# A change to a kernel

A Trainium2 kernel in raw Bass. Each change is traced through the code before it is run; then its result is given, and at the end why.

## The inputs

From the reference program:

~~~python
D_MODEL = 1024
BATCH = 1
SEQ = 512
DEPTH = 2
GRID_W = 64
CTX_LEN = 256
ROPE_BASE = 10000.0
ALPHA = (2 * DEPTH) ** 0.25
BETA = (8 * DEPTH) ** -0.25
N_EVEN = (DEPTH + 1) // 2
N_ODD = DEPTH // 2
Q_BLOCK = 128
EPS = 1e-5
NEG = -1e30
H_MLA = 8
MLA_NOPE = 64
MLA_ROPE = 32
MLA_V = 64
MLA_Q_LORA = 384
MLA_KV_LORA = 256
H_RET = 4
RET_DK = 128
RET_DV = 128
RET_CHUNK = 128
AB_IN = MLA_Q_LORA + MLA_KV_LORA + MLA_ROPE + 2 * H_RET * RET_DK + 2 * H_RET * RET_DV
AB_MIX = H_MLA * MLA_V + H_RET * RET_DV
H_M = 8
M_DK = 64
M_DV = 128
M_CHUNK = 64
CONV_W = 3
M_IN = 2 * H_M * M_DK + 2 * H_M * M_DV + 4 * H_M
M_MIX = H_M * M_DV
D_FF = -(-8 * D_MODEL // (3 * 256)) * 256
kernel_name = 'hybrid_mla_retention_mlstm_dit'
_drawn_inputs = setup_inputs
def setup_inputs(seed: int = 0) -> dict:
    key = jax.random.key(seed)
    ks = jax.random.split(key, 24)
    f32 = jnp.float32
    D = D_MODEL
    def nrm(k, shape, s):
        return s * jax.random.normal(k, shape, f32)
    ret_base = jnp.log1p(-(2.0 ** (-5.0 - jnp.arange(H_RET, dtype=f32))))
    f_lin = jnp.linspace(3.0, 6.0, H_M, dtype=f32)
    zeros_h = jnp.zeros((H_M,), f32)
    gate_base = jnp.stack([zeros_h, f_lin, zeros_h, f_lin])
    return {
        'x': nrm(ks[0], (BATCH, SEQ, D), 1.0),
        'c': nrm(ks[1], (BATCH, D), 1.0),
        'ctx': nrm(ks[2], (BATCH, CTX_LEN, D), 1.0),
        'c_ctx': nrm(ks[3], (D,), 1.0),
        'mod_w': nrm(ks[4], (DEPTH, D, 6 * D), 0.5 * D ** -0.5),
        'mod_b': nrm(ks[5], (DEPTH, 6 * D), 0.02),
        'ln_g': 1.0 + nrm(ks[6], (DEPTH, 2, D), 0.02),
        'ln_b': nrm(ks[7], (DEPTH, 2, D), 0.02),
        'ffn_w_in': nrm(ks[8], (DEPTH, D, 2 * D_FF), D ** -0.5),
        'ffn_w_out': nrm(ks[9], (DEPTH, D_FF, D), BETA * D_FF ** -0.5),
        'ab_w_in': nrm(ks[10], (N_EVEN, D, AB_IN), D ** -0.5),
        'mla_q_norm': 1.0 + nrm(ks[11], (N_EVEN, MLA_Q_LORA), 0.02),
        'mla_w_uq': nrm(ks[12], (N_EVEN, MLA_Q_LORA, H_MLA * (MLA_NOPE + MLA_ROPE)), MLA_Q_LORA ** -0.5),
        'mla_kv_norm': 1.0 + nrm(ks[13], (N_EVEN, MLA_KV_LORA), 0.02),
        'mla_w_ukv': nrm(ks[14], (N_EVEN, MLA_KV_LORA, H_MLA * (MLA_NOPE + MLA_V)), MLA_KV_LORA ** -0.5),
        'ret_log_decay': ret_base * (1.0 + nrm(ks[15], (N_EVEN, 2, H_RET), 0.05)),
        'ab_w_out': nrm(ks[16], (N_EVEN, AB_MIX, D), BETA * AB_MIX ** -0.5),
        'm_w_in': nrm(ks[17], (N_ODD, D, M_IN), D ** -0.5),
        'm_conv_w': nrm(ks[18], (N_ODD, CONV_W, 2 * H_M * M_DK), CONV_W ** -0.5),
        'm_conv_b': nrm(ks[19], (N_ODD, 2 * H_M * M_DK), 0.02),
        'm_gate_b': gate_base[None] + nrm(ks[20], (N_ODD, 4, H_M), 0.1),
        'm_norm_g': 1.0 + nrm(ks[21], (N_ODD, M_MIX), 0.02),
        'm_w_out': nrm(ks[22], (N_ODD, M_MIX, D), BETA * M_MIX ** -0.5),
    }
def setup_inputs(seed=0):
    import zlib
    import numpy as np
    out = dict(_drawn_inputs(seed))
    spreads = {}
    factors = {'ctx': 3.534,
     'c_ctx': 2.898,
     'mod_b': 4.931,
     'mla_q_norm': 8.0,
     'mla_w_uq': 8.0,
     'mla_kv_norm': 8.0,
     'mla_w_ukv': 3.29,
     'ret_log_decay': 3.245,
     'm_conv_b': 8.0,
     'm_norm_g': 8.0}
    for name, (base, spread) in spreads.items():
        noise = np.random.default_rng([zlib.crc32(name.encode()), seed]).standard_normal(out[name].shape)
        drawn = base * np.exp(spread * noise) if base else spread * noise
        out[name] = __import__('jax').numpy.asarray(drawn.astype(out[name].dtype))
    for name, factor in factors.items():
        out[name] = (out[name] * factor).astype(out[name].dtype)
    return out
~~~

## The kernel

This version passes the check below. Parts that the changes do not touch are left out, as marked.

~~~python
from contextlib import ExitStack
import numpy as np
import concourse.bass as bass
from concourse import mybir
F32 = mybir.dt.float32
F32R = mybir.dt.float32r
ALU = mybir.AluOpType
ACT = mybir.ActivationFunctionType
AX = mybir.AxisListType
P = 128
D = 1024
KD = D // P
LAT, CTX = 512, 256
T = LAT + CTX
TT = T // P
LT = LAT // P
# ... lines 17 to 22 left out
DQ = NOPE + ROPE
# ... lines 24 to 26 left out
H_M, M_DK, M_DV = 8, 64, 128
# ... lines 28 to 31 left out
UNIT = 1024
# ... lines 33 to 42 left out
V_QN, V_KVN, V_CW, V_CB, V_NG = 80, 83, 85, 109, 117
# ... lines 44 to 78 left out
    for first in range(0, P, ROPE):
# ... lines 80 to 87 left out
def build(nc, x, c, ctx, c_ctx, mod_w, mod_b, ln_g, ln_b, ffn_w_in, ffn_w_out, ab_w_in, mla_q_norm, mla_w_uq,
# ... lines 89 to 98 left out
    def sem(name):
        return es.enter_context(nc.semaphore(name))
# ... lines 101 to 113 left out
    epsc = sb("epsc", [P, 1])
    onec = sb("onec", [P, 1])
    qc = again[:, 56:60].rearrange("p (f n) -> p f n", f=2)
# ... lines 117 to 119 left out
    _, nx, whi1 = under(("nx_pad", [P, 2 * LAT], F32), ("nx", [P, 2, LAT], F32R), ("whi1", [P, 2, UNIT], F32R))
    lnbuf = sb("lnbuf", [P, 6, T])
    lnm, lnr, s1, s2 = (lnbuf[:, i, :] for i in range(4))
# ... lines 123 to 168 left out
    _, wsp_out0 = under(("wsp_out0_pad", [P, 320], F32), ("wsp_out0", [P, 2, 2, UNIT], F32R))
# ... lines 170 to 185 left out
    oT_a, hb = under(("oT_a", [P, KD // 2, LAT], F32R), ("hb", [P, LT, D], F32))
    _, oT_c = under(("oT_c_pad", [P, KD // 2 * LAT], F32), ("oT_c", [P, 2, LAT], F32R))
    hT1 = sb("hT1", [P, KD, T], F32R, at=m1)
# ... lines 189 to 195 left out
    hlo1_raw = under(("hlo1_raw", [P, KD, T], F32))
# ... lines 197 to 208 left out
    cpad = sb("cpad", [P, 2, T + 4], at=ph)
    cacc = sb("cacc", [P, 2, T + 2], at=ph)
    li = sb("li", [P, 2, T], at=ph)
# ... lines 212 to 219 left out
    _, wsp_out1 = under(("wsp_out1_pad", [P, 816], F32), ("wsp_out1", [P, 2, 2, UNIT], F32R))
    mst = sb("mst", [P, LT * H_M, 6], at=ph)
    mmv = sb("mmv", [P, LT * H_M, 2], at=ph)
    mrs = sb("mrs", [P, LT * H_M], at=ph)
# ... lines 224 to 233 left out
    pe_, qs, stt_, mo = (pe_a, pe_b), (qs_a, qs_b), (st_a, st_b), (mo_a, mo_b)
# ... lines 235 to 269 left out
    N_FX, N_Q, MOD_PRE = 4, 2, 3
# ... lines 271 to 273 left out
    NB = {}
# ... lines 275 to 299 left out
    NT = (T, LAT)
# ... lines 301 to 309 left out
    def q_bank(f):
        return PS[(2, 3, 0, 1, 2, 0, 1, 2)[f]]
    def q_made(f):
        return FT[0] + N_FFN + f + 1 + TILE_CREDIT
    def view(slot, k):
        return ring[:, slot, :].rearrange("p (k n) -> p k n", k=k)
    landed = [sem(f"landed{i}") for i in range(RING)]
    consts_in, tabs_in, x_in, wq_in, wkv_in, gate_in = (sem(s) for s in ("consts_in", "tabs_in", "x_in", "wq_in", "wkv_in", "gate_in"))
    unit_done, mod_pre_in = sem("unit_done"), sem("mod_pre_in")
    zq_hi, zq_lo, zq_cols, late_q = sem("zq_hi"), sem("zq_lo"), sem("zq_cols"), sem("late_q")
    vec_T, vec_ev, scol_ok, xT_mm, xT_ev = (sem(s) for s in ("vec_T", "vec_ev", "scol_ok", "xT_mm", "xT_ev"))
    mod_row, mod_T = sem("mod_row"), sem("mod_T")
    mod_ev = sem("mod_ev")
    input_full, input_hi, input_lo, xa_done, gains_ok = (sem(s) for s in ("input_full", "input_hi", "input_lo", "xa_done", "gains_ok"))
    ln_sub, ln_subp = sem("ln_sub"), sem("ln_subp")
    ip_ev, sq_made, rms_mm, rms_ln, rms_ready, cq_norm = (sem(s) for s in ("ip_ev", "sq_made", "rms_mm", "rms_ln", "rms_ready", "cq_norm"))
    rope_mm, rope_ev, rope_done, rg_ready = (sem(s) for s in ("rope_mm", "rope_ev", "rope_done", "rg_ready"))
    strip_in, strip_exp = sem("strip_in"), sem("strip_exp")
    ret_s, ret_p, ret_o, ret_ev, ret_var, ret_rstd = (sem(s) for s in ("ret_s", "ret_p", "ret_o", "ret_ev", "ret_var", "ret_rstd"))
    mp_mm, mp_ev, mrope_mm, mrope_ev, mrope_done, qr_cp = (sem(s) for s in ("mp_mm", "mp_ev", "mrope_mm", "mrope_ev", "mrope_done", "qr_cp"))
    att_s, att_nmx, att_exp, att_t, att_tA, att_tB, att_o, att_n = (sem(s) for s in ("att_s", "att_nmx", "att_exp", "att_t", "att_tA", "att_tB", "att_o", "att_n"))
    oT_mm, oT_hi, oT_ev, z_ev = sem("oT_mm"), sem("oT_hi"), sem("oT_ev"), sem("z_ev")
    ln_sq, ln_sum1, ln_sum2, ln_mm, ln_mean, ln_var, ln_rstd, ln_norm, x_new = (sem(s) for s in ("ln_sq", "ln_sum1", "ln_sum2", "ln_mm", "ln_mean", "ln_var", "ln_rstd", "ln_norm", "x_new"))
    z_hi, z_lo, z_cols, late_gate = (sem(s) for s in ("z_hi", "z_lo", "z_cols", "late_gate"))
    hi_made, lo_made, ffn_tile, silu_done, h_done, uhi_done, ulo_done = (sem(s) for s in ("hi_made", "lo_made", "ffn_tile", "silu_done", "h_done", "uhi_done", "ulo_done"))
    kr_hi, qk_hi, qk_lo, att_r, att_p = (sem(s) for s in ("kr_hi", "qk_hi", "qk_lo", "att_r", "att_p"))
    gate_hi, gate_lo, gate_zero = (sem(s) for s in ("gate_hi", "gate_lo", "gate_zero"))
    gate_mm, gate_ev, f_ev, conv_done, silu_ev, vg_ev, pad_ok = (sem(s) for s in ("gate_mm", "gate_ev", "f_ev", "conv_done", "silu_ev", "vg_ev", "pad_ok"))
# ... lines 338 to 343 stand in the diff
    b_in, zg_made, mg_made, zc_dve, zc_pool, fin_rstd = (sem(s) for s in ("b_in", "zg_made", "mg_made", "zc_dve", "zc_pool", "fin_rstd"))
    fin_scaled, fin_pool, fin_dve = sem("fin_scaled"), sem("fin_pool"), sem("fin_dve")
    dve_step, act_step, pool_step = sem("dve_step"), sem("act_step"), sem("pool_step")
    F_COLS = [0, P, 2 * P, 3 * P, 4 * P, C_KR] + [C_RQ + P * i for i in range(4)] + [C_RK + P * i for i in range(4)]
    NF = len(F_COLS)
    RET_TILES = [(j, 0) for j in range(TT)] + [(j, 1) for j in range(LT, TT)]
# ... lines 350 to 354 left out
    NP = H_M // 2
# ... lines 356 to 363 left out
    M_SCALE, R_SCALE, A_SCALE = M_DK ** -0.5, RET_D ** -0.5, DQ ** -0.5
# ... lines 365 to 387 left out
    NORM_ENDS = (2, 4, 6, 8)
# ... lines 389 to 391 left out
    def _(sp):
# ... lines 393 to 398 left out
        def mod_units(l, g, first=0):
# ... lines 400 to 443 left out
        def ffn_units(l):
            first = NB[f"ffn{l}"]
# ... lines 446 to 497 left out
        for by, t, q in FIN_OUT:
            made[by] += 1
            sp.wait_ge(fin_dve if by == "d" else fin_pool, made[by])
            cols = slice(512 * q, 512 * (q + 1))
# ... lines 502 to 504 left out
    def _(pe):
# ... lines 506 to 512 left out
        def mod_rows(l, g, pair, first=0, end=KD):
# ... lines 514 to 520 left out
        def mod_rows_stacked(l, g, bank, first=0, end=KD):
# ... lines 522 to 577 left out
        def feature_chunk(f, ks):
            hi = DQ if f == 5 else P
            split_unit("in0", f)
            for k in ks:
                if f < 2:
                    pe.wait_ge(input_lo, k + 1)
                w_hi, w_lo = (wsp_in0[:, a, f % 2, k * P:k * P + hi] for a in range(2))
# ... lines 585 to 614 left out
        def token_major(stage, i0, banks, wsp, h_hi, h_lo, ready, between=()):
            for q in range(4):
                i = i0 + q
                split_unit(stage, i)
                for k in (2 * q, 2 * q + 1):
                    w_hi, w_lo = (wsp[a][:, i % 2, 512 * (k % 2):512 * (k % 2) + 512] for a in range(2))
                    for t, b in banks:
                        if k == 0:
                            ready(b)
                        cols = slice(t * P, (t + 1) * P)
# ... lines 625 to 778 left out
            for t in range(NT[l] // P):
                mm = pe.transpose(oT_bank(l, c)[:, t * P:(t + 1) * P], source(c, t), ident)
            mm.then_inc(oT_mm, 1)
        def m_source(c, t):
            return mo[c // 4][:, t, c % 4 * P:(c % 4 + 1) * P]
        def out_projection(l, source, h_lo, wsp):
# ... lines 785 to 792 stand in the diff
            for m in range(KD):
                if m < 4:
                    pe.wait_ge(oT_ev, KD * l + (5 + m if l == 0 else 2 * m + 1))
                else:
                    pe.wait_ge(z_ev, ZB[l] + m - 3)
                split_unit(f"out{l}", m)
                for k in range(KD):
                    if m == 0:
                        pe.wait_ge(oT_ev, KD * l + k + 1)
                    w_hi, w_lo = (wsp[:, a, m % 2, k * P:(k + 1) * P] for a in range(2))
                    mm = project(op_pair(m), w_hi, w_lo, out_hi(l, k), h_lo[:, k, :], k == 0, k == KD - 1, SEGS[l])
                mm.then_inc(unit_done, 1)
        def ln_sums(i):
            l = i // 2
            for q, (src, ready, count) in enumerate(((s1, ln_sum1, i + 1), (s2, ln_sum2, KD * (i + 1)))):
                pe.wait_ge(ready, count)
                for a, b, _ in SEGS[l]:
                    mm = pe.matmul(ln_pairs(i)[q][:, a:b], ones, src[:, a:b], start=True, stop=True)
                mm.then_inc(ln_mm, 1)
        def ffn(l):
            U, J = FB[l], JB[l]
            z0 = ZB[l] + KD
            for third, (j0, nj) in enumerate(THIRDS):
                def tile(s, k, hi, lo, last):
                    return project(PS[s], w_part(s, 0)[:, k * P:(k + 1) * P], w_part(s, 1)[:, k * P:(k + 1) * P], hi, lo, k == 0, last, SEGS[l])
                def late_tile(s, k):
                    ws = slice(k * P, (k + 1) * P)
# ... lines 820 to 823 left out
                if third == 0:
                    pe.wait_ge(z_cols, l + 1)
                    for s in range(4):
# ... lines 827 to 835 left out
                        mm.then_inc(ffn_tile, 1)
# ... lines 837 to 839 left out
                    for k in range(KD + 1):
                        if k < KD:
                            pe.wait_ge(input_lo, KD * (2 * l + 1) + k + 1)
                        for s, ks in ((0, k), (1, k - 1)):
                            if 0 <= ks < KD:
# ... lines 845 to 847 left out
                                if ks == KD - 1:
                                    mm.then_inc(ffn_tile, 1)
                    pe.wait_ge(h_done, J + 2 + H_CREDIT)
                    for s in (2, 3):
# ... lines 852 to 854 left out
                        mm.then_inc(ffn_tile, 1)
                with pe.Fori(0 if third else 2, nj // 2) as it:
                    for s in range(4):
# ... lines 858 to 864 left out
                        mm.then_inc(ffn_tile, 1)
                U += 2 * nj
                with pe.Fori(0, 2) as it:
                    for s in range(4):
# ... lines 869 to 876 left out
                        mm.then_inc(ffn_tile, 1)
# ... lines 878 to 880 left out
        out_projection(0, lambda c, t: rg[:, t, (c - 4) * P:(c - 3) * P],
                       hx[:, 1], wsp_out0)
        ffn(0)
        pe.wait_ge(zq_cols, 1)
        pe.wait_ge(z_ev, ZB[1] - 1)
        for f in range(N_Q):
            pe.wait_ge(lo_made, FB[0] + N_FFN + f + 1)
# ... lines 888 to 901 stand in the diff
        pe.wait_ge(mod_pre_in, 16 * MOD_PRE)
        for k in range(MOD_PRE):
            for b in range(4):
                pe.matmul(rows2[32 * b:32 * b + 2, :], s_kv[:, k, :], mod_pre[:, k, 256 * b:256 * (b + 1)], start=(k == 0), stop=False)
        mod_rows_stacked(1, 2, rows2, MOD_PRE, KD - 1)
        def m_chunk(f, k):
            w_hi, w_lo = (w_part(f, a)[:, k * P:(k + 1) * P] if f < N_FX else (whi1, wlo1)[a][:, f % 2, k * P:(k + 1) * P] for a in range(2))
            return project(q_bank(f), w_hi, w_lo, hT1[:, k, :], hlo1[:, k, :], k == 0, k == KD - 1,
                           ALL_SEGS if f >= 4 else ALL_SEGS[:1])
        rest = [(1, 2, rows2, KD - 1)] + [(1, 3, rows3, k) for k in range(KD)]
        for k in range(KD + LAG):
            if k < KD:
                pe.wait_ge(input_lo, 2 * KD + k + 1)
            for f, kf in ((2, k), (3, k - LAG)):
                if 0 <= kf < KD:
# ... lines 917 to 919 left out
                    if kf == KD - 1:
                        mm.then_inc(ffn_tile, 1)
# ... lines 922 to 925 left out
        pe.wait_ge(late_q, 2)
# ... lines 927 to 930 left out
        for f in range(4, 8):
# ... lines 932 to 936 left out
            if f >= 5:
                pe.wait_ge(f_ev, f - 2)
# ... lines 939 to 943 left out
        token_major("in1", 8, [(t, t) for t in range(TT)], *in1_parts, lambda b: pe.wait_ge(f_ev, (6, 7, 8)[b // 2]))
# ... lines 945 to 993 left out
        def m_scores(p):
            pe.wait_ge(mexp, 4 * p + 4)
            for c in range(LT):
                for b in range(2):
                    rows, cols = slice(M_DK * b, M_DK * (b + 1)), slice(c * P, (c + 1) * P)
# ... lines 999 to 1013 left out
        def m_values(i):
# ... lines 1015 to 1021 left out
            cols = slice(c * P, (c + 1) * P)
# ... lines 1023 to 1035 left out
            mm.then_inc(m_o, 1)
# ... lines 1037 to 1039 left out
        for p in range(1, NP + 1):
# ... lines 1041 to 1055 left out
            if p == NP:
                for c in range(4):
                    if c % 2 == 0:
                        pe.wait_ge(mn_done, c // 2 + 1)
# ... lines 1060 to 1085 left out
    def _(act):
        steps = 0
        def step(ins):
            nonlocal steps
            steps += 1
            ins.then_inc(act_step, 1)
            act.wait_ge(act_step, steps)
# ... lines 1093 to 1096 left out
        for src, at, nr in rows:
# ... lines 1098 to 1104 left out
        act.activation(scol[:, :], vcol[:, V_C:V_C + 16], ACT.Silu).then_inc(scol_ok, 1)
        def split_high(stage, i, w_hi, width=UNIT):
            n = NB[stage] + i
            act.wait_ge(landed[n % RING], 16 * (n // RING + 1))
            if i >= (N_FX + 2 if stage == "in1" else 2):
                act.wait_ge(unit_done, UB[stage] + i - 1)
# ... lines 1111 to 1117 stand in the diff
                    ins = act.activation(raw[:, k, a:b], xT[:, k, a:b], ACT.Identity, bias=bias(k, v), scale=scale(k, v))
                ins.then_inc(input_full, 1)
                act.wait_ge(input_full, KD * i + k + 1)
                if i == 2 and k == 0:
                    act.wait_ge(ffn_tile, q_made(N_Q - 1))
                act.activation(hi[:, k, 0:b], raw[:, k, 0:b], ACT.Copy).then_inc(input_hi, 1)
                if split_after is None:
                    split(k)
                elif k in split_after:
                    split(split_after.index(k))
        act.wait_ge(mod_ev, MOD_AT[0, 1])
        next_input(0, hx[:, 0], hx_raw[:, 1], lambda k, v: modc[:, 0, 1, k, v:v + 1], lambda k, v: modc[:, 0, 0, k, v:v + 1],
                   xT_ev, 0,
                   lambda i: split_high("in0", i, wsp_in0[:, 0]))
        def strips(h):
            b, lgf, lgb = h % 2, h, H_RET + h
            act.wait_ge(strip_in, 2 * h + 1)
            act.activation(strip[:, b, 0:REL_W], strip[:, b, 0:REL_W], ACT.Exp, scale=lgc[:, 0, lgf:lgf + 1])
            act.activation(strip[:, b, REL_W:], rel[:, 0:S2_W], ACT.Exp, scale=lgc[:, 0, lgf:lgf + 1], bias=lgc[:, 2, lgf:lgf + 1])
            act.activation(stripb, stripb, ACT.Exp, scale=lgc[:, 1, lgb:lgb + 1]).then_inc(strip_exp, 1)
        def strips_end(h):
            lgb = H_RET + h
            act.wait_ge(strip_in, 2 * h + 2)
            act.activation(stripb[:, 0:S2_W], rel[:, 0:S2_W], ACT.Exp, scale=lgc[:, 1, lgb:lgb + 1],
                           bias=lgc[:, 3, lgb:lgb + 1]).then_inc(strip_exp, 1)
        def inverse_rms(i, k):
            act.wait_ge(rms_mm, i + 1)
            act.activation(rms[:, i, :], PS[3][:, 0:T], ACT.Ln, scale=1.0 / (k * P), bias=epsc[:, :]).then_inc(rms_ln, 1)
            act.wait_ge(rms_ln, i + 1)
            act.activation(rms[:, i, :], rms[:, i, :], ACT.Exp, scale=-0.5).then_inc(rms_ready, 1)
        act.wait_ge(eps_ok, 1)
        for f in range(NF):
# ... lines 1150 to 1160 left out
            act.activation(dst, src, ACT.Copy).then_inc(ip_ev, 1)
# ... lines 1162 to 1170 left out
        for i in range(3):
            act.activation(rv[:, 2 * i:2 * i + 2, :], PS[i][:, :].rearrange("p (t d) -> p t d", t=2), ACT.Copy).then_inc(ip_ev, 1)
# ... lines 1173 to 1193 left out
        def att_high(h):
            ks_, qs_ = kss[h % 2], qss[h % 2]
            act.wait_ge(qr_cp, h + 1)
            if h < 2:
                act.activation(ks_[NOPE:DQ, 0, :], krope[NOPE:DQ, :], ACT.Copy).then_inc(kr_hi, 1)
# ... lines 1199 to 1201 left out
            act.activation(qs_[0:DQ, 0, :], qh[0:DQ, h, :], ACT.Copy).then_inc(qk_hi, 1)
        for m, (kind, i) in enumerate(MLA):
            if m == 3:
                act.wait_ge(ret_var, 1)
                step(act.activation(rrs[:, :], rmv[:, :, 1], ACT.Ln, bias=epsc[:, :]))
                act.activation(rrs[:, :], rrs[:, :], ACT.Exp, scale=-0.5).then_inc(ret_rstd, 1)
# ... lines 1208 to 1213 left out
            else:
                dst, scale = (qh, A_SCALE) if kind == "q_nope" else (kh, 1.0)
# ... lines 1216 to 1227 left out
        def att_copy(it):
# ... lines 1229 to 1233 left out
            act.activation(dst, PS[2][:, 0:LAT].rearrange("p (j q) -> p j q", q=P), ACT.Copy).then_inc(att_tA, 1)
# ... lines 1235 to 1248 left out
        def layer_norm(i):
            l, nt = i // 2, NT[i // 2]
            act.activation(lnr[:, 0:1], epsc[:, :], ACT.Ln)
            act.wait_ge(ln_mm, 2 * i + 1)
            sums = ln_pairs(i)[0][:, 0:nt]
            act.activation(lnm[:, 0:nt], sums, ACT.Copy, scale=1.0 / D)
            act.activation(s1[:, 0:nt], sums, ACT.Square, scale=1.0 / D).then_inc(ln_mean, 1)
# ... lines 1256 to 1262 stand in the diff
        def late_high(l, m):
            act.wait_ge(z_ev, ZB[l] + m + 1)
            for a, b, v in SEGS[l]:
                ins = act.activation(zhi[:, m, a:b], xT[:, m, a:b], ACT.Copy, scale=gain[:, 2 * l, 0, m, v:v + 1])
            ins.then_inc(z_hi, 1)
        def ffn_split(l, u, s, width, n_of):
            act.wait_ge(landed[(NB[f"ffn{l}"] + s) % RING], n_of)
            if not isinstance(u, int) or u - 3 + TILE_CREDIT > 0:
                act.wait_ge(ffn_tile, u + (TILE_CREDIT - 3))
# ... lines 1272 to 1282 stand in the diff
                    act.wait_ge(att_n, H_MLA)
                if l == 0:
                    ins = act.activation(out_hi(l, c)[:, 0:nt], op_pair(c)[:, 0:nt] if c >= 4 else att[:, c, 0:nt], ACT.Copy)
# ... lines 1286 to 1291 stand in the diff
                else:
                    ffn_split_static(l, m + 2 - KD, UNIT)
                if m == 0:
                    act.wait_ge(gains_ok, 2 * l + 1)
                late_high(l, m)
                ln_square(2 * l, m)
            act.wait_ge(unit_done, UB[f"out{l}"] + KD)
            ffn_split_static(l, 2, UNIT)
            ffn_split_static(l, 3, UNIT)
            layer_norm(2 * l)
        def ffn(l):
            nt, first = NT[l], NB[f"ffn{l}"]
            def split(u, s, width, n_of):
# ... lines 1305 to 1307 left out
            def late_silu(j):
                act.wait_ge(late_gate, 2 * l + j + 1)
                for a, b, v in SEGS[l]:
                    ins = act.activation(sg[:, j, a:b], sg[:, j, a:b], ACT.Silu, bias=late_c[:, j, 1, 2 * v + 1:2 * v + 2])
                ins.then_inc(silu_done, 1)
            def late_u(j):
                act.wait_ge(h_done, JB[l] + j + 1 + H_CREDIT)
                act.activation(hidden(0, j)[0][:, 0:nt], hu[:, j, 0:nt], ACT.Copy).then_inc(uhi_done, 1)
# ... lines 1316 to 1326 left out
            for third, (j0, nj) in enumerate(THIRDS):
                def silu(it, jj):
                    act.wait_ge(ffn_tile, it * 4 + (FT[l] + V + 2 * jj + 2 + TILE_CREDIT))
                    act.wait_ge(h_done, it * 2 + (J + jj - 1 + H_CREDIT))
                    act.activation(sg[:, jj, 0:nt], PS[2 * jj + 1][:, 0:nt], ACT.Silu).then_inc(silu_done, 1)
                def high(it, jj):
# ... lines 1333 to 1335 left out
                    act.activation(dst, hu[:, jj, 0:nt], ACT.Copy).then_inc(uhi_done, 1)
# ... lines 1337 to 1343 left out
                last = nj // 2 - 1
                for jj in range(2):
# ... lines 1346 to 1348 left out
                    silu(last, jj)
                    high(last, jj)
                V += 2 * nj
                for m in range(KD):
# ... lines 1353 to 1358 left out
                    if third == 2 and l == 0:
                        if m == 0:
                            act.wait_ge(gains_ok, 2)
                        act.activation(zqhi[:, m, 0:LAT], xT[:, m, 0:LAT], ACT.Copy, scale=gain[:, 1, 0, m, 0:1]).then_inc(zq_hi, 1)
# ... lines 1363 to 1365 left out
                    if third == 2 and l == 1:
                        if m == 0:
                            act.dma_start(bfin[:, :], ln_b[1, 1].partition_broadcast(P)).then_inc(b_in, 16)
                        if m == KD - 2:
                            act.activation(fs[:, 32:33], epsc[:, :], ACT.Sqrt)
                        g = V_LG + KD * 3 + m
                        act.activation(zfin[:, m, :], xT[:, m, 0:LAT], ACT.Copy, scale=vcol[:, g:g + 1]).then_inc(zg_made, 1)
                V += KD
# ... lines 1374 to 1379 stand in the diff
        act.dma_start(wgr[:, :, :], m_w_in[0].rearrange("(k p) n -> p k n", p=P)[:, :, C_MG:C_MG + 4 * H_M]).then_inc(gate_in, 16)
# ... lines 1381 to 1387 stand in the diff
            ins = act.activation(wg[:, 0, :, 32 * g:32 * g + H_M], wgr[:, :, H_M * g:H_M * (g + 1)], ACT.Copy)
        ins.then_inc(gate_hi, 1)
        def conv_in(f):
            if f >= 4:
                split_high("in1", f + 2, whi1)
# ... lines 1393 to 1399 stand in the diff
            else:
                act.wait_ge(unit_done, UB["in1"] + f + 1)
            act.wait_ge(conv_done, f - 1)
            ins = act.activation(cpad[:, f % 2, 1:1 + LAT], q_bank(f)[:, 0:LAT], ACT.Copy)
            if f >= 4:
                ins = act.activation(cpad[:, f % 2, LAT + 3:T + 3], q_bank(f)[:, LAT:T], ACT.Copy)
            ins.then_inc(f_ev, 1)
        def conv_out(f):
            act.wait_ge(conv_done, f + 1)
            bias = vcol[:, V_CB + f:V_CB + f + 1]
            if f < 4:
                act.activation(mq[:, f, :], cacc[:, f % 2, 0:LAT], ACT.Silu, bias=bias).then_inc(silu_ev, 1)
            else:
                act.activation(mk[:, f - 4, 0:LAT], cacc[:, f % 2, 0:LAT], ACT.Silu, bias=bias)
# ... lines 1414 to 1419 stand in the diff
                           bias=gb[32 * g:32 * g + H_M, :]).then_inc(gate_ev, 1)
        act.wait_ge(ls_in, 1)
        step(act.activation(lf[0:H_M, :, :], gbc[0:H_M, :, :], ACT.Exp))
        act.activation(lf[0:H_M, :, :], lf[0:H_M, :, :], ACT.Ln, bias=onec[0:H_M, :]).then_inc(ls_ln, 1)
        for f in range(2, 8):
# ... lines 1425 to 1428 left out
        split_high("in1", 10, whi1)
        act.wait_ge(floor_in, 1)
        act.activation(gbc[0:H_M, :, 0:LAT], gbc[0:H_M, :, 0:LAT], ACT.Exp, scale=-1.0).then_inc(floor_ok, 1)
# ... lines 1432 to 1438 left out
        act.activation(qx[0:H_M, :, :], qr[0:H_M, :, :], ACT.Copy).then_inc(qx_hi, 1)
        act.wait_ge(rows_ok, 1)
        act.activation(nx[0:H_M, :, :], negm[0:H_M, :, :], ACT.Copy).then_inc(nx_hi, 1)
        act.activation(selx[0:NROW, 0:SEL_W // (T - LAT), LAT:T], selr[0:NROW, :].rearrange("p (k n) -> p k n", n=T - LAT),
                       ACT.Copy).then_inc(sel_ok, 1)
# ... lines 1444 to 1461 left out
        split_high("in1", 22, whi1)
        act.wait_ge(tr_ev, 3)
        def m_inverse_std(i):
            act.wait_ge(mvar, i + 1)
            cols = slice(LT * NORM_ENDS[i - 1] if i else 0, LT * NORM_ENDS[i])
            step(act.activation(mrs[:, cols], mmv[:, cols, 1], ACT.Ln, bias=epsc[:, :]))
            act.activation(mrs[:, cols], mrs[:, cols], ACT.Exp, scale=-0.5).then_inc(mrstd, 1)
        def m_exps(p, b):
            h = 2 * p + b
            act.wait_ge(m_mb, h + 1)
            if p >= 2:
                act.wait_ge(m_o, LT * (p - 1))
            for d in range(2):
                for c in range(LT):
                    cols = slice(c * P, (c + 1) * P)
                    ins = act.activation(pe_[p % 2][:, b, d, cols], half(d)[:, cols], ACT.Exp, bias=acol[:, d, c, h:h + 1])
                ins.then_inc(mexp, 1)
        m_exps(0, 0)
        split_high("in1", 23, whi1)
        m_exps(0, 1)
        out_gates(1)
        for p in range(1, NP + 1):
            i = LT * (p - 1)
            if p < NP:
                m_exps(p, 0)
            if p >= 2:
# ... lines 1488 to 1494 stand in the diff
        for i, k in enumerate(FIN_POOL):
            act.activation(mgf[:, i, :], half(4), ACT.Copy, scale=again[:, KD * 3 + k:KD * 3 + k + 1]).then_inc(mg_made, 1)
        act.activation(lnm[:, 0:LAT], half(4), ACT.Copy).then_inc(ln_mean, 1)
        act.wait_ge(ln_var, 4)
        act.activation(fs[:, 16:20], fs[:, 12:16], ACT.Sqrt).then_inc(ln_rstd, 1)
        act.wait_ge(fin_rstd, 1)
        for t, q in FIN_ACT:
            act.wait_ge(out_mm, LT * q + t + 1)
            act.activation(orow[:, t, 512 * q:512 * (q + 1)], fin_bank(t, q), ACT.Copy, scale=fs[:, 20 + t:21 + t]).then_inc(fin_scaled, 1)
    @block.vector
    def _(dve):
        steps = 0
        def step(ins):
            nonlocal steps
            steps += 1
            ins.then_inc(dve_step, 1)
            dve.wait_ge(dve_step, steps)
# ... lines 1512 to 1514 left out
        dve.memset(epsc[:, :], EPS).then_inc(eps_ok, 1)
# ... lines 1516 to 1546 left out
        def low_chunk(i, k, hi, lo, raw):
            n = T if i < 3 else LAT
            dve.wait_ge(input_hi, KD * i + k + 1)
            dve.tensor_tensor(lo[:, k, 0:n], raw[:, k, 0:n], hi[:, k, 0:n].bitcast(F32), ALU.subtract).then_inc(input_lo, 1)
# ... lines 1551 to 1572 left out
        def rope(r, bank, X, tab, tmp, lo, hi, mm, ev, done):
            dve.wait_ge(mm, r + 1)
            dve.tensor_tensor(tmp[lo:hi, :], bank[lo:hi, :], tab[lo:hi, 1, :], ALU.mult).then_inc(ev, 1)
            step(dve.tensor_tensor(X, X, tab[lo:hi, 0, :], ALU.mult))
            dve.tensor_tensor(X, X, tmp[lo:hi, :], ALU.add).then_inc(done, 1)
# ... lines 1578 to 1585 left out
        def strips_args(h):
# ... lines 1587 to 1590 left out
            dve.tensor_scalar(stripb, rel[:, :], -far, 0.0, ALU.add, ALU.min).then_inc(strip_in, 1)
        def strips_mask(h):
# ... lines 1593 to 1596 left out
            dve.tensor_tensor(a, a, stripb, ALU.add).then_inc(strip_in, 1)
# ... lines 1598 to 1655 left out
        def att_low(h):
# ... lines 1657 to 1662 left out
            dve.tensor_tensor(qs_[0:DQ, 1, :], qh[0:DQ, h, :], qs_[0:DQ, 0, :].bitcast(F32), ALU.subtract).then_inc(qk_lo, 1)
# ... lines 1664 to 1678 left out
        def att_inverse(it):
            dve.wait_ge(att_exp, it + 1)
            dve.reciprocal(den[:, 1, it:it + 1], den[:, 0, it:it + 1]).then_inc(att_r, 1)
# ... lines 1682 to 1731 left out
        def layer_norm(i, parts=None, between=None):
# ... lines 1733 to 1736 left out
            dve.tensor_scalar(s2[:, 0:nt], s2[:, 0:nt], 0.0, EPS, ALU.max, ALU.add).then_inc(ln_var, 1)
            def centre(k):
                dve.tensor_tensor(xT[:, k, 0:nt], xT[:, k, 0:nt], lnm[:, 0:nt], ALU.subtract).then_inc(ln_sub, 1)
# ... lines 1740 to 1742 left out
            for k in range(KD):
# ... lines 1744 to 1747 left out
                dve.tensor_tensor(xT[:, k, 0:nt], xT[:, k, 0:nt], lnr[:, 0:nt], ALU.mult).then_inc(ln_norm, 1)
# ... lines 1749 to 1757 left out
        def late_low(l, m):
            dve.wait_ge(z_hi, KD * l + m + 1)
            for a, b, v in SEGS[l]:
                ins = dve.scalar_tensor_tensor(zlo[:, m, a:b], xT[:, m, a:b], gain[:, 2 * l, 0, m, v:v + 1],
                                               zhi[:, m, a:b].bitcast(F32), ALU.mult, ALU.subtract)
            ins.then_inc(z_lo, 1)
        def zq_low(m):
            dve.wait_ge(zq_hi, m + 1)
            dve.scalar_tensor_tensor(zqlo[:, m, 0:LAT], xT[:, m, 0:LAT], gain[:, 1, 0, m, 0:1], zqhi[:, m, 0:LAT].bitcast(F32),
                                     ALU.mult, ALU.subtract).then_inc(zq_lo, 1)
        def zq_columns():
            g_, b_ = gain[:, 1, 0, :, 0], gain[:, 1, 1, :, 0]
            step(dve.tensor_scalar(zqhi[:, :, LAT], g_, -1.0, None, ALU.mult))
            step(dve.tensor_copy(zqhi[:, :, LAT + 1], b_))
# ... lines 1772 to 1783 stand in the diff
            for a, b, at, v in LATE_TOKENS[l]:
                ins = dve.scalar_tensor_tensor(dst[:, a:b], lnm[:, a:b], late_c[:, j, g, 2 * v:2 * v + 1],
                                               PS[2 * j + g][:, at:at + b - a], ALU.mult, ALU.add)
            step(ins)
            return dve.tensor_tensor(dst[:, 0:nt], dst[:, 0:nt], lnr[:, 0:nt], ALU.mult)
        def late_gates(l, j):
            dve.wait_ge(ffn_tile, FT[l] + 2 * j + 2 + TILE_CREDIT)
# ... lines 1791 to 1794 left out
        def late_product(l, j):
            dve.wait_ge(silu_done, JB[l] + j + 1)
            for a, b, v in SEGS[l]:
                ins = dve.scalar_tensor_tensor(hu[:, j, a:b], hu[:, j, a:b], late_c[:, j, 0, 2 * v + 1:2 * v + 2], sg[:, j, a:b],
                                               ALU.add, ALU.mult)
            ins.then_inc(h_done, 1)
        def late_rest(l, j):
            nt, (hi, lo) = NT[l], hidden(0, j)
            dve.wait_ge(uhi_done, JB[l] + j + 1 + U_CREDIT)
            dve.tensor_tensor(lo[:, 0:nt], hu[:, j, 0:nt], hi[:, 0:nt].bitcast(F32), ALU.subtract).then_inc(ulo_done, 1)
        def out_projection(l, in_lo):
            nt = NT[l]
            for c in range(KD):
                dve.wait_ge(oT_hi, KD * l + c + 1)
                hi = out_hi(l, c)[:, 0:nt].bitcast(F32)
                if l == 0:
                    ins = dve.tensor_tensor(in_lo[:, c, 0:nt], op_pair(c)[:, 0:nt] if c >= 4 else att[:, c, 0:nt], hi, ALU.subtract)
                else:
                    ins = dve.scalar_tensor_tensor(in_lo[:, c, 0:nt], oT_bank(l, c)[:, 0:nt], vcol[:, V_NG + c:V_NG + c + 1], hi,
                                                   ALU.mult, ALU.subtract)
                ins.then_inc(oT_ev, 1)
            for v in range(2 - l):
                g_at, b_at = NT[l] + 2 * v, NT[l] + 2 * v + 1
                g_, b_ = gain[:, 2 * l, 0, :, v], gain[:, 2 * l, 1, :, v]
                step(dve.tensor_scalar(zhi[:, :, g_at], g_, -1.0, None, ALU.mult))
                step(dve.tensor_copy(zhi[:, :, b_at], b_))
                dve.scalar_tensor_tensor(zlo[:, :, g_at], g_, -1.0, zhi[:, :, g_at].bitcast(F32), ALU.mult, ALU.subtract)
                ins = dve.tensor_tensor(zlo[:, :, b_at], b_, zhi[:, :, b_at].bitcast(F32), ALU.subtract)
            ins.then_inc(z_cols, 1)
            for m in range(KD):
                dve.wait_ge(unit_done, UB[f"out{l}"] + m + 1)
                dve.wait_ge(xa_done, KD * 2 * l + m + 1)
                z_update(l, 2, m, op_pair(m))
                if m >= 1:
                    late_low(l, m - 1)
                    ln_sum(2 * l, m - 1, ZB[l] + m)
            late_low(l, KD - 1)
            ln_sum(2 * l, KD - 1, ZB[l] + KD)
            parts = {3: late_gates, 4: late_values, 5: late_product, 7: late_rest}
            layer_norm(2 * l, (hhi, hlo, hlo_raw), between=lambda k: parts[k](l, 0) if k in parts else None)
            for part in (late_gates, late_values, late_product, late_rest):
                part(l, 1)
        def final_norm():
            dve.wait_ge(ln_mm, 7)
            for k in range(FIN_POOL[0]):
# ... lines 1840 to 1843 left out
                dve.scalar_tensor_tensor(zfin[:, k, :], sums, again[:, KD * 3 + k:KD * 3 + k + 1], zfin[:, k, :],
                                         ALU.mult, ALU.add).then_inc(zc_dve, 1)
                if k == 2:
# ... lines 1847 to 1850 left out
                    dve.tensor_scalar(fs[:, 12:16], fs[:, 12:16], 0.0, EPS, ALU.max, ALU.add).then_inc(ln_var, 1)
                if k == 3:
                    dve.wait_ge(ln_rstd, 4)
                    dve.reciprocal(fs[:, 20:24], fs[:, 16:20]).then_inc(fin_rstd, 1)
            dve.wait_ge(fin_rstd, 1)
            dve.wait_ge(b_in, 16)
            for t, q in FIN_DVE:
                dve.wait_ge(out_mm, LT * q + t + 1)
                cols = slice(512 * q, 512 * (q + 1))
                dve.scalar_tensor_tensor(orow[:, t, cols], fin_bank(t, q), fs[:, 20 + t:21 + t], bfin[:, cols],
                                         ALU.mult, ALU.add).then_inc(fin_dve, 1)
        def ffn(l):
            nt = NT[l]
            V, J, z0 = 0, JB[l], ZB[l] + KD
            for third, (j0, nj) in enumerate(THIRDS):
                with dve.Fori(0 if third else 1, nj // 2) as it:
                    for jj in range(2):
# ... lines 1868 to 1872 left out
                        hi = uhi[:, bass.ds(j, 1), 0:nt].rearrange("p a t -> p (a t)")
                        lo = ulo[:, bass.ds(j, 1), 0:nt].rearrange("p a t -> p (a t)")
                        dve.tensor_tensor(lo, hu[:, jj, 0:nt], hi.bitcast(F32), ALU.subtract).then_inc(ulo_done, 1)
                V += 2 * nj
                for m in range(KD):
# ... lines 1878 to 1883 left out
                    dve.wait_ge(ffn_tile, FT[l] + V + m + 1 + TILE_CREDIT)
# ... lines 1885 to 1919 left out
        def scan(dst, src, d, op, init):
            for a, b in ((LAT, T), (0, LAT)):
                sl = slice(a, b) if d == 0 else slice(b - 1, a - 1 if a else None, -1)
                step(dve.tensor_tensor_scan(dst[0:H_M, d, sl], src[0:H_M, d, sl], src[0:H_M, d, sl], init, op, ALU.bypass))
                last = T - 1 if d == 0 else LAT
# ... lines 1925 to 1948 left out
        first = slice(0, P), slice(LAT - P, LAT)
# ... lines 1950 to 1968 left out
        dve.tensor_tensor(qx[SPLIT_ROW:NROW, :, :], qr[0:H_M, :, :], qx[0:H_M, :, :].bitcast(F32), ALU.subtract).then_inc(qx_lo, 1)
        dve.wait_ge(nx_hi, 1)
        dve.tensor_tensor(nx[SPLIT_ROW:NROW, :, :], negm[0:H_M, :, :], nx[0:H_M, :, :].bitcast(F32), ALU.subtract).then_inc(nx_lo, 1)
# ... lines 1972 to 2012 left out
        def m_denominators(i):
            p, c = divmod(i, LT)
            dve.wait_ge(m_o, i + 1)
# ... lines 2016 to 2037 left out
        def m_aggregate(p):
            for j in range(2 * p * LT, (2 * p + 2) * LT):
                ins = dve.bn_aggr(mmv[:, j, :], mst[:, j, :])
            ins.then_inc(mvar, 1)
# ... lines 2042 to 2045 left out
        for p in range(1, NP + 1):
            i = LT * (p - 1)
            if p < NP:
# ... lines 2049 to 2053 left out
            if p < NP:
# ... lines 2055 to 2057 left out
            if p < NP:
                m_weigh(p)
            m_denominators(i + 2)
            m_stats(i + 1)
            if p < NP:
                m_states(p)
            m_denominators(i + 3)
# ... lines 2065 to 2081 stand in the diff
    @block.gpsimd
    def _(pool):
        def scale_chunk(k):
            pool.wait_ge(input_full, k + 1)
            pool.tensor_scalar(xT[:, k, 0:T], xT[:, k, 0:T], ALPHA, None, ALU.mult).then_inc(xa_done, 1)
        def residual_chunk(i, k):
            nt = NT[(i + 1) // 2]
            pool.wait_ge(input_full, KD * (i + 1) + k + 1)
            pool.tensor_scalar(xT[:, k, 0:nt], xT[:, k, 0:nt], again[:, KD * i + k:KD * i + k + 1],
                               again[:, 32 + KD * i + k:32 + KD * i + k + 1], ALU.mult, ALU.add).then_inc(xa_done, 1)
        def layer_norm(i):
            nt = NT[i // 2]
            pool.wait_ge(ln_mean, i + 1)
            for k in range(SUB_DVE, KD):
                pool.tensor_tensor(xT[:, k, 0:nt], xT[:, k, 0:nt], lnm[:, 0:nt], ALU.subtract).then_inc(ln_subp, 1)
        def split_low(stage, i, w_hi, w_lo):
            n = NB[stage] + i
            pool.wait_ge(hi_made, SB[stage] + i + 1)
            pool.tensor_tensor(w_lo[:, i % 2, :], ring[:, n % RING, :], w_hi[:, i % 2, :].bitcast(F32),
                               ALU.subtract).then_inc(lo_made, 1)
        def ffn_low(l, u, s, width):
            pool.wait_ge(hi_made, u)
            pool.tensor_tensor(w_part(s, 1)[:, 0:width], ring[:, (NB[f"ffn{l}"] + s) % RING, 0:width],
                               w_part(s, 0)[:, 0:width].bitcast(F32), ALU.subtract).then_inc(lo_made, 1)
        def out_projection(l, wsp):
            split_low(f"out{l}", 0, wsp[:, 0], wsp[:, 1])
            split_low(f"out{l}", 1, wsp[:, 0], wsp[:, 1])
            for m in range(KD):
                if m + 2 < KD:
                    split_low(f"out{l}", m + 2, wsp[:, 0], wsp[:, 1])
                else:
                    ffn_low(l, FB[l] + m + 2 - KD + 1, m + 2 - KD, UNIT)
                ln_sum(2 * l, m)
            for v in (2, 3):
                ffn_low(l, FB[l] + v + 1, v, UNIT)
            layer_norm(2 * l)
        def ln_sum(i, m):
# ... lines 2119 to 2122 left out
            else:
                pool.wait_ge(ln_sum2, KD * i + m)
                pool.tensor_tensor(s2[:, 0:nt], s2[:, 0:nt], sq[:, m % 2, 0:nt], ALU.add).then_inc(ln_sum2, 1)
# ... lines 2126 to 2170 left out
        pool.wait_ge(ffn_tile, q_made(N_FX - 1))
        for s in range(2):
            pool.memset(cpad[:, s, 0:1], 0.0)
            pool.memset(cpad[:, s, LAT + 1:LAT + 3], 0.0).then_inc(pad_ok, 1)
            pool.memset(cpad[:, s, T + 3:T + 4], 0.0).then_inc(pad_ok, 1)
        for i in range(N_FX, N_IN1):
            split_low("in1", i, whi1, wlo1)
            if i == 8:
                pool.wait_ge(input_full, 3 * KD)
                pool.wait_ge(late_q, N_Q)
                pool.memset(qx[0:NROW, :, :].bitcast(F32), 0.0).then_inc(row_zero, 1)
                pool.memset(nx[0:NROW, :, :].bitcast(F32), 0.0).then_inc(row_zero, 1)
            if i == 14:
                pool.wait_ge(gate_mm, 1)
                pool.wait_ge(sel_ok, 1)
                pool.memset(mv[:, :, :, M_DV:M_DV + 1], 1.0).then_inc(ones_ok, 1)
# ... lines 2187 to 2190 left out
        def m_normalise(p):
# ... lines 2192 to 2199 left out
            cols = slice(2 * p * M_DV, (2 * p + 2) * M_DV)
            gates = mo[p // 2][:, :, p % 2 * 2 * M_DV:(p % 2 + 1) * 2 * M_DV]
# ... lines 2202 to 2218 left out
        for i, (t, q) in enumerate(FIN_ACT):
            pool.wait_ge(fin_scaled, i + 1)
            cols = slice(512 * q, 512 * (q + 1))
# ... lines 2222 to 2242 left out
~~~

## The check

Each version is built for the chip and then run in the instruction-level simulator with its race detector on. The run must end, and the outputs must be finite and agree with the reference within bounds. A version can fail by a data race, a semaphore race, a deadlock, NaN or inf, wrong values, a read of memory that it has not written, or a refusal by the build. The simulator fills memory that was never written with NaN and refuses most reads of bytes that still belong to an earlier tile. The race detector takes semaphore waits and drains, with what follows from them, as order. Queue order serves between TensorE's matmuls and transposes, except in the row-tile case below; on another engine it does not order a compute instruction's write after an earlier compute instruction's read, whatever the distance. It also counts as data races, when nothing orders them, two engines on one PSUM bank and 32-partition quadrant, reads included; two matmuls from different row tiles of one tiling mode into one bank and quadrant; and two Pool instructions in which different Q7 cores both read or both write the same 16 partitions, the cores being counted from each operand's start partition. A wait on an engine's compute instruction covers its earlier compute instructions. Most reads of SBUF or PSUM bytes last written under another tensor's name are refused, padding included.

## Change 1, to the kernel above

~~~diff
--- before.py
+++ after.py
@@ -338,6 +338,7 @@
     ls_in, ls_ln, rows_ok, floor_in, floor_ok, tr_mm, tr_ev = (sem(s) for s in ("ls_in", "ls_ln", "rows_ok", "floor_in", "floor_ok", "tr_mm", "tr_ev"))
     row_zero, nx_hi, nx_lo, wr_in, wr_exp, qr_in, qx_hi, qx_lo, sel_ok = (sem(s) for s in ("row_zero", "nx_hi", "nx_lo", "wr_in", "wr_exp", "qr_in", "qx_hi", "qx_lo", "sel_ok"))
     m_kt, m_kw, m_mb, mexp, msel, m_qb, m_q, m_s, m_p, m_u, m_st = (sem(s) for s in ("m_kt", "m_kw", "m_mb", "mexp", "msel", "m_qb", "m_q", "m_s", "m_p", "m_u", "m_st"))
+    mstd, m_gated, m_last = sem("mstd"), sem("m_gated"), sem("m_last")
     m_o, m_num, mvar, mrstd, mn_done = (sem(s) for s in ("m_o", "m_num", "mvar", "mrstd", "mn_done"))
     eps_ok, ones_ok = sem("eps_ok"), sem("ones_ok")
     out_mm, out_st = sem("out_mm"), sem("out_st")
@@ -785,8 +786,10 @@
             for c in (rg_chunks(0) if l == 0 else range(4, KD)):
                 if l == 1 and c == 4:
                     pe.wait_ge(m_num, LT * NP)
-                if l == 1 and c % 2 == 0:
+                if l == 1 and c < KD - 2 and c % 2 == 0:
                     pe.wait_ge(mn_done, c // 2 + 1)
+                if l == 1 and c >= KD - 2:
+                    pe.wait_ge(m_last, c - KD + 3)
                 if l == 0 and c == 7:
                     pe.wait_ge(mod_ev, MOD_AT[ATT_MODS[-1]])
                 turn_chunk(l, c, source)
@@ -888,14 +891,14 @@
             if f == 1:
                 pe.wait_ge(z_ev, ZB[1])
             for k in range(KD):
+                if f == 0 and k == KD - 2:
+                    ln_sums(1)
                 if f == 0:
                     pe.wait_ge(zq_lo, k + 1)
                 for w, z, st, sp_ in ((0, zqhi, k == 0, False), (0, zqlo, False, False), (1, zqhi, False, k == KD - 1)):
                     for a, b, at in LATE_MM[1]:
                         mm = pe.matmul(q_bank(f)[:, at:at + b - a], w_part(f, w)[:, k * P:(k + 1) * P], z[:, k, a:b], start=st, stop=sp_)
             mm.then_inc(ffn_tile, 1)
-            if f == 0:
-                ln_sums(1)
         rows2, rows3 = PS[0][:, T:], PS[1][:, T:]
         pe.wait_ge(ln_mean, 2)
         pe.wait_ge(ln_var, 2)
@@ -1111,7 +1114,7 @@
             act.activation(w_hi[:, i % 2, :], ring[:, n % RING, :], ACT.Copy).then_inc(hi_made, 1)
         def next_input(i, hi, raw, scale, bias, ready, first, split=None):
             segs = ALL_SEGS if i < 3 else SEGS[1]
-            split_after = {0: (0, 1), 2: (6, 7)}.get(i)
+            split_after = {0: (0, 1), 2: ()}.get(i)
             for k in range(KD):
                 act.wait_ge(ready, first + k + 1)
                 for a, b, v in segs:
@@ -1256,7 +1259,7 @@
             act.wait_ge(ln_var, i + 1)
             step(act.activation(lnr[:, 0:nt], s2[:, 0:nt], ACT.Ln))
             act.activation(lnr[:, 0:nt], lnr[:, 0:nt], ACT.Exp, scale=-0.5).then_inc(ln_rstd, 1)
-        def from_norm(i, hi, raw, split):
+        def from_norm(i, hi, raw, split=None):
             act.wait_ge(gains_ok, i + 1)
             next_input(i + 1, hi, raw, lambda k, v: gain[:, i, 0, k, v:v + 1], lambda k, v: gain[:, i, 1, k, v:v + 1],
                        ln_norm, KD * i, split)
@@ -1272,11 +1275,9 @@
             act.activation(w_part(s, 0)[:, 0:width], ring[:, (NB[f"ffn{l}"] + s) % RING, 0:width], ACT.Copy).then_inc(hi_made, 1)
         def ffn_split_static(l, v, width):
             ffn_split(l, FT[l] + v, v % 4, width, 16 * ((NB[f"ffn{l}"] + v) // RING + 1))
-        def out_projection(l, w_hi):
+        def out_inputs(l, first, end):
             nt = NT[l]
-            split_high(f"out{l}", 0, w_hi)
-            split_high(f"out{l}", 1, w_hi)
-            for c in range(KD):
+            for c in range(first, end):
                 if c in rg_chunks(l):
                     act.wait_ge(oT_mm, turned(l, c))
                 else:
@@ -1286,6 +1287,7 @@
                 else:
                     ins = act.activation(out_hi(l, c)[:, 0:nt], oT_bank(l, c)[:, 0:nt], ACT.Copy, scale=vcol[:, V_NG + c:V_NG + c + 1])
                 ins.then_inc(oT_hi, 1)
+        def out_projection(l, w_hi):
             for m in range(KD):
                 if m + 2 < KD:
                     split_high(f"out{l}", m + 2, w_hi)
@@ -1374,6 +1376,9 @@
                 J += nj
             if l == 0:
                 layer_norm(1)
+        split_high("out0", 0, wsp_out0[:, 0])
+        split_high("out0", 1, wsp_out0[:, 0])
+        out_inputs(0, 0, KD)
         out_projection(0, wsp_out0[:, 0])
         ffn(0)
         act.wait_ge(lo_made, FB[0] + N_FFN)
@@ -1381,7 +1386,7 @@
         for g in range(4):
             act.dma_start(gb[32 * g:32 * g + H_M, :], m_gate_b[0, g].unsqueeze(1)).then_inc(gate_in, 16)
         act.dma_start(selr[0:NROW, :], consts[0:NROW, K_SEL:K_SEL + SEL_W]).then_inc(gate_in, 16)
-        from_norm(1, hT1, hlo1_raw, lambda i: split_high("in1", i + N_FX, whi1))
+        from_norm(1, hT1, hlo1_raw)
         act.wait_ge(gate_in, 16 * 6)
         act.wait_ge(gate_zero, 1)
         for g in range(4):
@@ -1393,7 +1398,7 @@
             if f < N_Q:
                 act.wait_ge(pad_ok, 4)
                 act.wait_ge(late_q, f + 1)
-                act.activation(cpad[:, f, 1:1 + LAT], cacc[:, f, 0:LAT], ACT.Identity, bias=qc[:, f, 1:2]).then_inc(f_ev, 1)
+                act.activation(cpad[:, f, 1:1 + LAT], li[:, f, 0:LAT], ACT.Identity, bias=qc[:, f, 1:2]).then_inc(f_ev, 1)
                 return
             if f < N_FX:
                 act.wait_ge(ffn_tile, q_made(f))
@@ -1414,6 +1419,8 @@
                 act.activation(mk[:, f - 4, LAT:T], cacc[:, f % 2, LAT + 2:T + 2], ACT.Silu, bias=bias).then_inc(silu_ev, 1)
         for f in range(N_Q):
             conv_in(f)
+            split_high("in1", f + N_FX, whi1)
+        act.wait_ge(f_ev, N_Q)
         act.wait_ge(gate_mm, 1)
         for g, dst in enumerate((li, gt, li, gt)):
             act.activation(dst[0:H_M, g // 2, :], PS[3][32 * g:32 * g + H_M, 0:T], ACT.Identity,
@@ -1488,7 +1495,22 @@
                 m_inverse_std(p - 2)
             if p < NP:
                 m_exps(p, 1)
-        m_inverse_std(NP - 1)
+        act.wait_ge(m_o, LT * NP)
+        split_high("out1", 0, wsp_out1[:, 0])
+        split_high("out1", 1, wsp_out1[:, 0])
+        out_inputs(1, 0, 4)
+        last = slice((H_M - 2) * LT, H_M * LT)
+        act.wait_ge(mvar, NP)
+        act.activation(mrs[:, last], mmv[:, last, 1], ACT.Sqrt, bias=epsc[:, :]).then_inc(mstd, 1)
+        act.wait_ge(mrstd, NP)
+        for i, h in enumerate((H_M - 2, H_M - 1)):
+            for t in range(LT):
+                act.wait_ge(m_gated, i * LT + t + 1)
+                j = h * LT + t
+                ins = act.activation(mo[1][:, t, (2 + i) * M_DV:(3 + i) * M_DV], hb[:, t, h * M_DV:(h + 1) * M_DV], ACT.Copy,
+                                     scale=mrs[:, j:j + 1])
+            ins.then_inc(m_last, 1)
+        out_inputs(1, 4, KD)
         out_projection(1, wsp_out1[:, 0])
         ffn(1)
         act.wait_ge(ln_mm, 8)
@@ -1772,12 +1794,12 @@
             dve.scalar_tensor_tensor(zqlo[:, :, LAT], g_, -1.0, zqhi[:, :, LAT].bitcast(F32), ALU.mult, ALU.subtract)
             dve.tensor_tensor(zqlo[:, :, LAT + 1], b_, zqhi[:, :, LAT + 1].bitcast(F32), ALU.subtract).then_inc(zq_cols, 1)
         def late_query(f):
-            dve.wait_ge(ffn_tile, q_made(N_FX - 1))
+            dve.wait_ge(ffn_tile, q_made(f))
             step(dve.tensor_copy(qc[:, f, :], q_bank(f)[:, LATE_COL[1]:LATE_COL[1] + 2]))
             for a, b, at, _ in LATE_TOKENS[1]:
-                ins = dve.scalar_tensor_tensor(cacc[:, f, a:b], lnm[:, a:b], qc[:, f, 0:1], q_bank(f)[:, at:at + b - a], ALU.mult, ALU.add)
+                ins = dve.scalar_tensor_tensor(li[:, f, a:b], lnm[:, a:b], qc[:, f, 0:1], q_bank(f)[:, at:at + b - a], ALU.mult, ALU.add)
             step(ins)
-            dve.tensor_tensor(cacc[:, f, 0:LAT], cacc[:, f, 0:LAT], lnr[:, 0:LAT], ALU.mult).then_inc(late_q, 1)
+            dve.tensor_tensor(li[:, f, 0:LAT], li[:, f, 0:LAT], lnr[:, 0:LAT], ALU.mult).then_inc(late_q, 1)
         def late_tile(l, j, g, dst):
             nt, nc_ = NT[l], 2 * (2 - l)
             step(dve.tensor_copy(late_c[:, j, g, 0:nc_], PS[2 * j + g][:, LATE_COL[l]:LATE_COL[l] + nc_]))
@@ -2065,17 +2087,16 @@
             m_stats(i + 2)
         step(m_stats(LT * NP - 1))
         m_aggregate(NP - 1)
-        dve.wait_ge(mrstd, NP)
-        for h in (H_M - 2, H_M - 1):
+        dve.wait_ge(mvar, NP)
+        for i, h in enumerate((H_M - 2, H_M - 1)):
             for t in range(LT):
-                j = h * LT + t
                 dst = hb[:, t, h * M_DV:(h + 1) * M_DV]
-                ins = dve.tensor_scalar(dst, dst, mmv[:, j, 0:1], mrs[:, j:j + 1], ALU.subtract, ALU.mult)
-        step(ins)
-        cols = slice((H_M - 2) * M_DV, H_M * M_DV)
-        dve.wait_ge(mn_done, NP - 1)
-        gates = mo[1][:, :, 2 * M_DV:]
-        dve.tensor_tensor(gates, gates, hb[:, :, cols], ALU.mult).then_inc(mn_done, 1)
+                dve.scalar_tensor_tensor(dst, dst, mmv[:, h * LT + t, 0:1], mo[1][:, t, (2 + i) * M_DV:(3 + i) * M_DV],
+                                         ALU.subtract, ALU.mult).then_inc(m_gated, 1)
+                if i == 0 and t == 1:
+                    last = mrs[:, (H_M - 2) * LT:H_M * LT]
+                    dve.wait_ge(mstd, 1)
+                    dve.reciprocal(last, last).then_inc(mrstd, 1)
         gains(2)
         out_projection(1, hlo_out1)
         ffn(1)
~~~

### Trace

1. Hunks in order.
- Three new semaphores: `mstd`, `m_gated`, `m_last`.
- PE layer-1 turning: c=4 keeps `mn_done`, while c=6,7 wait on `m_last`.
- PE: `ln_sums(1)` moves from after tile f=0 to before its k=6.
- ACT: `split_after` for i=2 becomes `()`, and `from_norm` gets `split=None`.
- ACT: `out_inputs` is cut out of `out_projection`, and the layer-0 calls are rewritten.
- ACT: `conv_in(0..1)` reads `li`, in1 splits 4 and 5 follow it, and a wait `f_ev >= 2` is added.
- ACT tail: waits `m_o` 16, splits out1 0 and 1, does inputs 0..3, a Sqrt, eight scaled copies, then inputs 4..7.
- DVE: `late_query` waits `q_made(f)` and writes `li`.
- DVE tail: eight `scalar_tensor_tensor` and a reciprocal.

2. Semaphores. The printed lists plus the ring's come to about 150, and the Trainium skill gives the 256 on the core, of which some are reserved. Three more likely fit.

3. PE waits. For c=4, `c // 2 + 1` = 3. For c=6, `c - KD + 3` = 1, and for c=7 it is 2. The old fourth `mn_done` came from the removed DVE line; three remain for p=0..2, and nothing printed now asks for four. ACT gives `m_last` once per head after t=3, and a wait on it covers the earlier three copies. `m_source(6, t)` reads `mo[1]` columns 256:384, and i=0 writes `(2 + 0) * 128` = 256:384. For c=7 and i=1 both are 384:512.

4. `ln_sums(1)` inside an open group. Does it clear bits of `q_bank(0)` = PS[2]? A `start=True` matmul clears the bits of its whole bank on the quadrants it writes, here all four. Before the change these sums ran while PS[2] held unread results, and `rows2, rows3` in PS[0], PS[1] wait for `ln_mean` 2 and `ln_var` 2, which points to pairs PS[0], PS[1]. PS[2] is left alone. Are the old readers of those banks gone? The sums wait for `ln_sum1 >= 2` and `ln_sum2 >= 16`, which need all eight chunks of `xT`, so the z updates have read their banks.

5. Does the earlier `ln_mm` free `xT` too soon? Pool's centring writes `xT[:, k]` after `ln_mean` 2. Before, PE had waited for `zq_lo` 8; now only for 6. The DVE read in `zq_low(7)` must be ordered otherwise: through `ln_sum1`/`ln_sum2`, if the final `ln_sum` follows `zq_low(7)` on DVE. In the sibling `out_projection`, `late_low(l, KD - 1)` comes just before `ln_sum(2 * l, KD - 1, ...)`. The corresponding lines of `ffn` are left out. This stays a residual risk. No cycle appears: chunk 7 needs nothing from PE's k=6.

6. `late_query(f)` with the weaker wait. The bank read is PS[2] or PS[3], complete at `q_made(f)`; PE returns to them for f=4 after `late_q` 2. Tiles 2 and 3 use PS[0] and PS[1]. DVE had to issue this call after its layer-2 low chunks, since `q_made(3)` needs their `input_lo`. Those chunks wait on `input_hi`, behind ACT's wait for `q_made(1)`, so both query tiles are done reading `zqhi` and `zqlo`. What lay under `li` and whether tiles 2 and 3 still read it is decided in left-out lines.

7. Conv buffers. DVE's conv writes `cacc` without the old `q_made(3)` wait in front. It waits for `f_ev`, which comes after `pad_ok` 4, which Pool gives after `q_made(N_FX - 1)`. That chain restores the order. ACT then overwrites `li[0:H_M]` with gates after reading `li` in `conv_in`; queue order would not do for a write after a read, but `act.wait_ge(f_ev, N_Q)` does.

8. in1 splits. With `()`, `k in split_after` is false, so `None` is never called. Splits are 4, 5, then `f + 2` = 6 at f=4: none lost. Can PE starve? Pool did `split_low` 4 only after `q_made(3)`, so no ring slot of unit 4 was free earlier before either. ACT reaches split 4 after `late_q` 1 and `pad_ok` 4, both independent of tile 4. PE waits for `late_q` 2 and then for the split, with no printed cycle.

9. ACT tail trips. `m_inverse_std` still runs for 0..2. After `m_o` 16, inputs 0..3 wait on turns needing `mn_done` 1 and 2. Pool supplies these. Then `mvar` 4, Sqrt over `mrs[:, 24:32]`, `mstd` 1. DVE does t=0,1 of head 6, waits for `mstd`, inverts, and gives `mrstd` 4. ACT waits for 4. This cannot deadlock, as neither side's earlier items need the later ones. `mrstd` has two incrementers, but DVE's comes after `mstd`, which covers ACT's three.

10. Values. DVE forms (hb − mean)·gate; ACT multiplies by 1/sqrt(var+eps). Indices j=24..31 match h*4+t. Same product as before, and both SBUF tensor inputs start at partition 0. ACT overwrites the gate only after `m_gated`. Gate written before DVE reads it? `out_gates(1)` precedes `m_exps(1, ...)` on ACT, PE waits for `mexp`, and DVE waits for `m_o`. That covers an ACT writer; any other writer is in unseen lines.

11. Overlays. `oT_c` sits behind a pad of 4*512 = 2048 words, hence over `hb[:, 0, :]`, which ACT now reads for heads 6 and 7. If chunk 5 were in `oT_c`, its write would follow that read unordered. But before the change chunk 5 needed only `mn_done` 3 while DVE still worked on `hb` heads 6 and 7, so the passing version would have raced; `oT_c` thus must serve chunks 6 and 7. Chunk 7's write waits for `oT_mm` behind `m_last` 2, which covers both ACT reads. Chunk 6 lands on heads 0..3.

12. Other early writes: `wsp_out1` and `oT_a` now follow `m_o` 16 rather than `mvar` 4, and DVE may write `hlo_out1` while ACT reads `hb`, and without `mn_done` 3. The placement of `hlo_out1` and of what lies under `wsp_out1` is left out; nothing printed shows an overlap there.

13. Weighing: no printed line leads to a failure. The riskiest new access is ACT's read of `hb` beside `oT_c`, closed by `pe.wait_ge(m_last, c - KD + 3)`. What remains is a possible race through hidden placements (`li`, `wsp_out1`, `hlo_out1`) or the order of `zq_low(7)`. The forecast is a pass, with a data race as the alternative.

Verdict before the run: it passes the check (chance of passing: 67 in 100).

### Result

The version passed the check. It also gave the right result on a Trainium2 chip.

## Why change 1 passed

A near version failed with a data race:

~~~text
RaceCondition: Single-core race (core 0)
WRITE(li) without proper synchronization with prior op READ(li) which is Activation instruction #479, but this WRITE is only synchronized with Activation instructions through #478.
Prior Instruction I-9663 : ACT Activation wait:S[late_q]>=1 out=[dt.float32@cpad_set+1:[[1544, 128], [1, 512]]] in=[dt.float32@li_set:[[1536, 128], [1, 512]], dt.float32@again_set+57:[[64, 128], [1, 1]], 1, 0] func=ActivationFunctionType.Identity  update:S[f_ev]++1
[cut]
~~~

From that version to this one:

~~~diff
--- before.py
+++ after.py
@@ -1421,4 +1421,5 @@
             conv_in(f)
             split_high("in1", f + N_FX, whi1)
+        act.wait_ge(f_ev, N_Q)
         act.wait_ge(gate_mm, 1)
         for g, dst in enumerate((li, gt, li, gt)):
~~~

The place most easily broken is the reuse of `li`. The changed `late_query` puts the late query tiles there, and `conv_in` for f=0 and f=1 reads `li[:, f, 0:LAT]` on ACT. Further down the same queue the gate loop writes `dst[0:H_M, g // 2, :]` with `dst` equal to `li` at g=0 and g=2, so it writes over rows 0 to 7 of both slots.

The stated checker rule is that, outside TensorE, queue order does not order a compute instruction's write after an earlier compute instruction's read. The added `act.wait_ge(f_ev, N_Q)` supplies the order: the two reads are the only `f_ev` increments up to then, so the value 2 needs both complete.

The near version differs by that line alone. Its message names the prior read: `late_q>=1`, input `li_set`, bias at `again_set+57`, which is `qc[:, 0, 1:2]`, hence f=0, with `S[f_ev]++1`. The write was ordered only through #478, one short of #479. The writer's instruction is not printed; likely it is the g=0 gate activation. Neither `split_high` nor `gate_mm` waits for that read.

In the kernel before the change `conv_in` read `cacc`, so no such pair existed there.

The trace in hindsight. Step 7 decided it: it named ACT's gate write over `li` and closed it with `act.wait_ge(f_ev, N_Q)`.

Step 6 is false in "PE returns to them for f=4": `q_bank(4)` is PS[2] alone. PS[3] is not a bank of f=4 to 7; the gates are read from it.

Step 13 ranked `hb` beside `oT_c` as the riskiest access; the near run shows `li` to be a real one.

Steps 4, 5, 6, 11 and 12 leaned on left-out lines or inferred placements. The pass settles for the simulator the doubts over `zq_low(7)`, the memory under `li`, `wsp_out1` and `hlo_out1`; the line that orders `zq_low(7)` and the placements stay unseen.

To carry over. When a change moves data into a buffer that a later compute instruction on the same ACT queue overwrites, look for a semaphore wait that needs the completion of every earlier read, or, for ACT's own compute reads, an explicit drain; queue order does not serve for a compute instruction's write after an earlier compute instruction's read.
